# A change to a kernel

A Trainium2 kernel in raw Bass. Each change is traced through the code before it is run; then its result is given, and at the end why.

## The inputs

From the reference program:

~~~python
D_MODEL = 1024
BATCH = 1
SEQ = 512
DEPTH = 1
GRID_W = 64
CTX_LEN = 256
EPS = 1e-6
NA_HEADS = 8
HEAD_DIM = 64
NA_WIDTH = NA_HEADS * HEAD_DIM
NA_ROWS = 8
NA_COLS = 16
ROPE_THETA = 10000.0
SSD_HEADS = 8
SSD_HEAD_DIM = 64
SSD_WIDTH = SSD_HEADS * SSD_HEAD_DIM
SSD_GROUPS = 2
SSD_STATE = 128
SSD_CONV = 3
SSD_CHUNK = 128
GN = SSD_GROUPS * SSD_STATE
XBC_WIDTH = SSD_WIDTH + 2 * GN
MIX_WIDTH = NA_WIDTH + SSD_WIDTH
IN_WIDTH = 3 * NA_WIDTH + SSD_WIDTH + XBC_WIDTH + 2 * SSD_HEADS
D_FF = 2816
FFN_CONV = 3
N_MIXERS = 2
ATT_Q_HEADS = 16
ATT_KV_HEADS = 4
ATT_GROUP = ATT_Q_HEADS // ATT_KV_HEADS
ATT_HEAD_DIM = 64
WINDOW = 128
ATT_BLOCK = 128
REL_BUCKETS = 32
REL_MAX_DIST = 128
RET_HEADS = 4
RET_QK_DIM = D_MODEL // RET_HEADS
RET_V_DIM = 2 * RET_QK_DIM
RET_CHUNK = 128
ROPE_BASE = 10000.0
FFN_HIDDEN = -(-8 * D_MODEL // (3 * 256)) * 256
_drawn_inputs = setup_inputs
def setup_inputs(seed=0):
    out = dict(first_inputs(seed))
    for name, value in second_inputs(seed + 1).items():
        if name != "x":
            out[name + "_2"] = value
    return out
def setup_inputs(seed=0):
    import zlib
    import numpy as np
    out = dict(_drawn_inputs(seed))
    spreads = {}
    factors = {'ctx': 17.372,
     'rpb': 7.085,
     'ssd_conv_b': 8.0,
     'ssd_d': 8.0,
     'ffn_conv_b': 8.0,
     'att_sink_2': 8.0,
     'mix_norm_pre_2': 4.493,
     'mix_norm_post_2': 3.291,
     'ffn_norm_pre_2': 3.019,
     'ffn_norm_post_2': 4.415,
     'c_ctx': 5.075}
    for name, (base, spread) in spreads.items():
        noise = np.random.default_rng([zlib.crc32(name.encode()), seed]).standard_normal(out[name].shape)
        drawn = base * np.exp(spread * noise) if base else spread * noise
        out[name] = __import__('jax').numpy.asarray(drawn.astype(out[name].dtype))
    for name, factor in factors.items():
        out[name] = (out[name] * factor).astype(out[name].dtype)
    return out
~~~

## The kernel

This version passes the check below. Parts that the changes do not touch are left out, as marked.

~~~python
from contextlib import ExitStack
import concourse.bass as bass
import numpy as np
from concourse import mybir
ALU = mybir.AluOpType
ACT = mybir.ActivationFunctionType
F32 = mybir.dt.float32
F32R = mybir.dt.float32r
AX_X = mybir.AxisListType.X
P = 128
D = 1024
DC = D // P
S = 512
CTX = 256
ROWS = 8
# ... lines 16 to 44 left out
for _n, _w in [("ident", 128), ("trif", 128), ("trib", 128), ("ones", 128), ("mean", 128), ("mean512", 128), ("eps", 1), ("epseps", 1)]:
# ... lines 46 to 54 left out
A_HIN, A_XW, A_STATE, A_XDT, A_CS, A_CB, A_E = 2048, [23040, 24576], 1024, 0, 10240, 14336, 22016
# ... lines 56 to 72 left out
def build(nc, T):
    es = ExitStack()
    with es:
# ... lines 76 to 89 left out
        small = sb("small", [P, 1024])
        cdec = sb("chunk_decay", [P, 96])
        ysq_buf = sb("y_squares", [P, S])
        wdt_hi, wdt_lo = sb("w_dt_hi", [P, DC * 16], F32R), sb("w_dt_lo", [P, DC * 16], F32R)
        with nc.sbuf_tensor("arena", [P, ARENA], F32) as arena:
            pass
        sb("arena_start", [P, A_OVER])
        over = sb("arena_rounded", [P, 16384], F32R)
        sb("arena_end", [P, ARENA - A_OVER - 16384])
        def view(tensor, at, *dims):
            v = tensor[:, at:at + int(np.prod(dims))]
            if len(dims) == 2:
                return v.rearrange("p (a b) -> p a b", b=dims[1])
            if len(dims) == 3:
                return v.rearrange("p (a b c) -> p a b c", b=dims[1], c=dims[2])
            return v
        def view4(tensor, at, a, b, c):
            return tensor[:, at:at + a * b * c].rearrange("p (a b c) -> p a b c", b=b, c=c)
        def A(at, *dims):
            return view(arena, at, *dims)
        def par_(name, rows=P):
            return par[0:rows, PCOL[name][0]:PCOL[name][0] + PCOL[name][1]]
        def con_(name):
            return con[:, CCOL[name][0]:CCOL[name][0] + CCOL[name][1]]
        ident, trif, trib, ones = con_("ident"), con_("trif"), con_("trib"), con_("ones")
        conv = par_("conv").rearrange("p (t n) -> p t n", t=4)
        fconv = par_("fconv").rearrange("p (t n) -> p t n", t=4)
        silu_c, mod1, gain1 = view(small, 0, DC, 2), view(small, 16, 16, 2), view(small, 48, DC, 2)
        modb = view(small, 64, 32)
        gain2 = view(small, 96, DC)
        mod2 = view(small, 104, 48)
        silu_c2, gain3, gain4 = view(small, 152, DC), view(small, 160, DC), view(small, 168, DC)
        post1, post2 = view(small, 176, DC), view(small, 184, DC)
        neg_max, row_sum, row_inv, sink_e = (view(small, 192 + 16 * k, 16) for k in range(4))
        neg_a = small[:, 368:384]
        neg_sink, sink_in, ctx_top = view(small, 256, 16), view(small, 272, 16), view(small, 288, 16)
        dtok = view(small, 520, 6, 32)
        cscol = view(small, 712, 2, 48)
        tmp48 = view(small, 808, 2, 48)
        wend = view(small, 904, 2, 48)
        par_in, con_in, x_in, ctx_in, wdt_in, x_again, cs_in, con2_in = map(sem, (
            "par_in", "con_in", "x_in", "ctx_in", "wdt_in", "x_again", "cs_in", "con2_in"))
        raw_in = [sem(f"raw_in{s}") for s in range(2)]
        ada_in = [sem(f"ada_in{s}") for s in range(2)]
        row_in = [sem(f"row_in{s}") for s in range(4)]
        hi_done, lo_done = sem("hi_done"), sem("lo_done")
        half_used = sem("half_used")
        tile_free = sem("tile_free")
        rot_done = sem("rot_done")
        ctx_done, ctx_free = sem("ctx_done"), sem("ctx_free")
        silu_done, ada_used = sem("silu_done"), sem("ada_used")
        row_done, row_out, modt_done, mod_ready = sem("row_done"), sem("row_out"), sem("modt_done"), sem("mod_ready")
        dve_ch = sem("dve_chain")
        sq_done, sq_used, mean_done = sem("sq_done"), sem("sq_used"), sem("mean_done")
        xn_done, aff_done, h_low = sem("xn_done"), sem("aff_done"), sem("h_low")
        hctx_high, hctx_low = sem("hctx_high"), sem("hctx_low")
        tap_done, tap_silu = sem("tap_done"), sem("tap_silu")
        dt_done, dt_act, dt_dve = sem("dt_done"), sem("dt_act"), sem("dt_dve")
        tr_done, tr_out = sem("tr_done"), sem("tr_out")
        row1_done, row1_out, modb_ready = sem("row1_done"), sem("row1_out"), sem("modb_ready")
        brow_done, brow_sb, brow_out, copies_out = sem("brow_done"), sem("brow_sb"), sem("brow_out"), sem("copies_out")
        bias_in, bias2_in = sem("bias_in"), [sem(f"bias2_in{s}") for s in range(2)]
        qk_high = sem("qk_high")
        down_free = sem("down_free")
        low_chunks_read = sem("low_chunks_read")
        g_hi, g_split = sem("g_hi"), sem("g_split")
        out_done = sem("out_done")
        xrt_ps, xrt_out, prow_ps, prow_out = sem("xrt_ps"), sem("xrt_out"), sem("prow_ps"), sem("prow_out")
        o_done, o_sq, o_bias, o_root, o_inv, o_scaled = map(sem, ("o_done", "o_sq", "o_bias", "o_root", "o_inv", "o_scaled"))
        add_left, add_right, x_left, x_right, x_bias, x_root, x_inv, xn_left, xn_right = map(sem, (
            "add_left", "add_right", "x_left", "x_right", "x_bias", "x_root", "x_inv", "xn_left", "xn_right"))
        at1 = {n: sem(f"att1_{n}") for n in ("zero", "scores", "top", "nmax", "probs", "rinv", "norm", "ptr", "pt", "pv", "ohi", "olo")}
# ... lines 162 to 168 stand in the diff
        row_slot = [ada[:, 0:BLK], ada[:, BLK:], A(A_ACC1, BLK), A(A_ACC1 + BLK, BLK)]
        X, XR, HC = A(A_X, DC, S), A(A_XR, DC, S), A(A_HCTX, DC, CTX)
        row1, row2 = A(A_ROW1, 1024), A(A_ROW2, 1024)
        HID = A(A_HID, FC, S)
        q1, kT, kcT, vcT = view4(arena, A_QT, 4, 2, S), A(A_KT, 4, S), A(A_KCT, 4, CTX), A(A_VCT, 4, CTX)
        xsT, xscT, bT, bcT, cT, zT = (A(A_XST, 4, S), A(A_XSCT, 4, CTX), A(A_BT, 2, S), A(A_BCT, 2, CTX),
                                      A(A_CT, 2, S), A(A_ZT, 4, S))
        vkey, vctx, xtok, btok = A(A_VKEY, 8, 512), A(A_VCTX, 2, 512), A(A_XTOK, 6, 512), A(A_BTOK, 6, 256)
        cosT, sinT, tmp = A(A_COS, S), A(A_SIN, S), A(A_TMP, 4, 512)
        mask = ada[:, 3072:3840].rearrange("p (v r c) -> p v r c", v=3, r=8)
        bias_w = ada[:, 0:3072].rearrange("p (r h c) -> p r h c", h=NA_HEADS, r=8)
        dtraw, dt_col = arena[0:16, A_DTRAW:A_DTRAW + S + CTX], [view(ysq_buf, 96 * k, 6, 16) for k in range(4)]
        onehot, negrow, brow = (arena[0:32, A_CON2:A_CON2 + 512], arena[0:16, A_CON2 + 512:A_CON2 + 1024],
                                arena[0:16, A_CON2 + 1024:A_CON2 + 1536])
        hc_hi, hc_lo = view(over, A_HCH - A_OVER, DC, CTX), view(over, A_HCH - A_OVER + DC * CTX, DC, CTX)
        aside = {b: (over[:, at:at + BLK], over[:, at + BLK:at + 2 * BLK]) for b, at in A_ASIDE.items()}
        def high_aside(act, b):
            act.wait_ge(raw_in[b % 2], 16 * (b // 2 + 1))
            nc.scalar.activation(aside[b][0], w_raw[b % 2][:], ACT.Copy).then_inc(hi_done, 1)
        def low_aside(pool, b):
            pool.wait_ge(hi_done, b + 1)
            for q in range(4):
                part = slice(q * 512, q * 512 + 512)
                last = nc.gpsimd.tensor_tensor(aside[b][1][:, part], w_raw[b % 2][:, part], aside[b][0][:, part], ALU.subtract)
            last.then_inc(lo_done, 1)
        def load_ada(eng, src, c, off=0):
            eng.wait_ge(ada_used, c - 1 + off)
            s = c % 2
            eng.dma_start(ada[:, s * BLK:(s + 1) * BLK], src).then_inc(ada_in[s], 16)
        def load_block(sp, b, off=0):
            if b >= 2 or not isinstance(off, int):
                sp.wait_ge(lo_done, (b - 1) + off)
            src = T["w"][bass.ds(b + off, 1)].rearrange("a p n -> p (a n)")
            sp.dma_start(w_raw[b % 2][:], src).then_inc(raw_in[b % 2], 16)
        def high(act, b, off=0, used=None):
            act.wait_ge(raw_in[b % 2], 16 * (b // 2 + 1) + off * 8)
            if b >= 2:
                act.wait_ge(half_used, 2 * (b - 1 if used is None else used) + 2 * off)
            nc.scalar.activation(w_hi[b % 2][:], w_raw[b % 2][:], ACT.Copy).then_inc(hi_done, 1)
        def low(pool, b, off=0, used=None):
            pool.wait_ge(hi_done, b + 1 + off)
            if b >= 2:
                pool.wait_ge(half_used, 2 * (b - 1 if used is None else used) + 2 * off)
            for q in range(4):
                part = slice(q * 512, q * 512 + 512)
                last = nc.gpsimd.tensor_tensor(w_lo[b % 2][:, part], w_raw[b % 2][:, part], w_hi[b % 2][:, part], ALU.subtract)
            last.then_inc(lo_done, 1)
        def chunk_products(b, ft, bank, k, first=0, final=DC - 1):
            hi, lo = (w[b % 2][:, :].rearrange("p (f k n) -> p f k n", f=2, k=DC) for w in (w_hi, w_lo))
            for m, (w, x) in enumerate(((hi, h_hi), (hi, h_lo), (lo, h_hi))):
                last = nc.tensor.matmul(bank[:, :], w[:, ft, k, :], x[:, k, :], start=k == first and m == 0, stop=k == final and m == 2)
            return last
        def products(pe, b, ft, bank, off=0):
            if ft == 0:
                pe.wait_ge(lo_done, b + 1 + off)
            for k in range(DC):
                last = chunk_products(b, ft, bank, k)
            last.then_inc(half_used, 1)
        def lead(pe, b, h_from, between=None):
            pe.wait_ge(lo_done, b + 1)
            for k in range(DC):
                pe.wait_ge(h_low, h_from + k + 1)
                for ft in (0, 1):
                    last = chunk_products(b, ft, ps[ft], k)
                    if k == DC - 1:
                        last.then_inc(half_used, 1)
            if between:
                between()
            pe.wait_ge(lo_done, b + 2)
            for ft in (0, 1):
                for k in range(DC):
                    last = chunk_products(b + 1, ft, ps[2 + ft], k)
                last.then_inc(half_used, 1)
        def down_products(pe, b, off, gslot, bank_free=None):
            pe.wait_ge(lo_done, b + 1 + off)
            hi, lo = (w[b % 2][:, :].rearrange("p (k f n) -> p k f n", k=2, f=DC) for w in (w_hi, w_lo))
            def product(k, f):
                for m, (w, x) in enumerate(((hi, h_hi), (hi, h_lo), (lo, h_hi))):
# ... lines 247 to 286 left out
        def squares(act, r, c, src, buf, n=S, scale=1.0):
# ... lines 288 to 290 left out
            nc.scalar.activation(buf[:, k % 2, 0:n], src, ACT.Square, scale=scale).then_inc(sq_done, 1)
# ... lines 292 to 303 left out
        def mean(pe, r, buf, bank, n=S):
            pe.wait_ge(sq_used, 8 * r + 8)
            s = buf[:, 2, 0:n] if r != 1 else tmp[:, 3, 0:n]
            for t in range(n // P):
                last = nc.tensor.matmul(ps[bank][:, t:t + 1], s[:, t * P:(t + 1) * P], con_("mean")[:, 0:1], start=True, stop=True)
            last.then_inc(mean_done, 1)
        def mean_head(pe, r, buf, bank):
            pe.wait_ge(sq_used, 8 * r + 7)
            for t in range(4):
                nc.tensor.matmul(ps[bank][:, t:t + 1], buf[:, 2, t * P:(t + 1) * P], con_("mean")[:, 0:1], start=t == 0, stop=False)
        def mean_last(pe, r, buf, bank):
            pe.wait_ge(sq_done, 8 * r + 8)
            for t in range(4):
                last = nc.tensor.matmul(ps[bank][:, t:t + 1], buf[:, 1, t * P:(t + 1) * P], con_("mean")[:, 0:1], start=False, stop=t == 3)
# ... lines 318 to 322 left out
        def root(act, r, bank, n=S, eps="eps"):
# ... lines 324 to 328 left out
        def spread(pe, r, bank, n=S, of=None):
# ... lines 330 to 332 left out
            for t in range(n // P):
                last = nc.tensor.matmul(ps[bank][:, t * P:(t + 1) * P], col[:, t:t + 1].to_broadcast([P, P]), ident, start=True, stop=True)
            return last
        def affine(act, m, gain, shift, xn, hb, aside=None, turned=None):
            for c in range(DC):
# ... lines 338 to 340 left out
                nc.scalar.activation(h_hi[:, c, :], src, ACT.Identity, bias=shift(c), scale=gain(c))
                if k >= 2:
                    act.wait_ge(h_low, k - 1)
                nc.scalar.activation(hb[:, c % 2, :], src, ACT.Identity, bias=shift(c),
                                     scale=gain(c)).then_inc(aff_done, 1)
# ... lines 346 to 375 left out
        for t in range(4):
            for half in range(2):
                TR.append(([v_win[t][:, f, 128 * half:128 * half + 128] for f in range(4)], vkey[:, 2 * t + half, :]))
# ... lines 379 to 434 left out
        def out1(G, odd):
            j, t = G // 4, G % 4
            rows, at = slice(64 * odd, 64 * odd + 64), 128 * odd
            hi, lo = (h[rows, j:j + 1, :].rearrange("p a (r t c) -> p (a t) r c", r=ROWS, t=4)[:, t] for h in (h_hi, h_lo))
            return hi, lo, ps[7][rows, at:at + 128].rearrange("p (r c) -> p r c", r=ROWS)
        def attention1_act(act, turns):
            s = at1
            def exp(G, odd):
# ... lines 443 to 446 left out
                nc.scalar.activation(prob1[u % 4], ps[SCORE1[u % 3]][:, :], ACT.Exp, scale=-1.0, bias=neg_max[:, u % 16:u % 16 + 1],
# ... lines 448 to 457 left out
            def out_high(G):
                act.wait_ge(s["pv"], G + 1)
                for odd in range(2):
                    hi, lo, src = out1(G, odd)
                    nc.scalar.activation(hi, src, ACT.Copy).then_inc(s["ohi"], 1)
# ... lines 463 to 472 left out
        def attention1_dve(dve, turns):
            s = at1
            def top(G, odd):
# ... lines 476 to 482 left out
                nc.vector.tensor_tensor_reduce(out=local, in0=local, in1=bias_w[:, :, 2 * j + odd, at:at + 32], scale=-1.0,
# ... lines 484 to 489 left out
            def out_low(G):
                for odd in range(2):
                    dve.wait_ge(s["ohi"], 2 * G + odd + 1)
                    hi, lo, src = out1(G, odd)
                    nc.vector.tensor_tensor(lo, src, hi, ALU.subtract).then_inc(s["olo"], 1)
# ... lines 495 to 522 left out
        def span2(G):
            g, t = G // 4, G % 4
            lo, hi = max(t - 1, 0), min(t + 1, 3) + 1
            return g, t, lo, hi
# ... lines 527 to 531 left out
        def attention2_pe(pe, ahead):
            s = at2
            def scores(G, hq):
                g, t, lo, hi = span2(G)
# ... lines 536 to 538 left out
                for part in range(2):
                    last = nc.tensor.matmul(ps[SCORE2[u % 3]][:, 0:128 * (hi - lo)], q2[:, 4 * g + hq, t * 128:(t + 1) * 128],
                                            k2[:, g, part, lo * 128:hi * 128], start=part == 0, stop=part == 1)
                last.then_inc(s["scores"], 1)
            def turn(G, hq):
                g, t, lo, hi = span2(G)
# ... lines 545 to 549 left out
                for kb in range(hi - lo):
# ... lines 551 to 553 left out
            def weigh(G):
                g, t, lo, hi = span2(G)
# ... lines 556 to 559 left out
                for odd in range(2):
                    for kb in range(hi - lo):
                        last = nc.tensor.matmul(ps[7][64 * odd:64 * odd + 64, 0:256], vtok2[:, lo + kb, g, :],
                                                pt2[:, G % 2, kb, 256 * odd:256 * odd + 256], start=kb == 0, stop=kb == hi - lo - 1)
# ... lines 564 to 587 left out
        def attention2_act(act, ahead):
            s = at2
            def exp(G, hq):
                g, t, lo, hi = span2(G)
# ... lines 592 to 595 left out
                w = 128 * (hi - lo)
                nc.scalar.activation(prob2[:, u % 8, 0:w], ps[SCORE2[u % 3]][:, 0:w], ACT.Exp, scale=-1.0, bias=neg_max[:, u % 16:u % 16 + 1],
                                     accum_out=row_sum[:, u % 16:u % 16 + 1]).then_inc(s["probs"], 1)
            def copy(G, hq):
                g, t, lo, hi = span2(G)
# ... lines 601 to 604 left out
                n = hi - lo
# ... lines 606 to 614 left out
            for G in range(NG + 2):
# ... lines 616 to 630 left out
                if G < NG:
                    exp(G, 3)
                    act.wait_ge(s["sinkin"], G + 1)
                    nc.scalar.activation(sink_e[:, four], sink_in[:, four], ACT.Exp).then_inc(s["sinke"], 1)
        def attention2_dve(dve, link, ahead):
            s = at2
            if ahead:
                link(nc.vector.tensor_scalar(neg_sink, par_("sink"), -1.0, None, ALU.mult))
            def top(G, hq):
                g, t, lo, hi = span2(G)
                u, w, off = 4 * G + hq, 128 * (hi - lo), (1 - (t - lo)) * 128
# ... lines 642 to 645 left out
                nc.vector.tensor_tensor_reduce(out=ps[SCORE2[u % 3]][:, 0:w], in0=ps[SCORE2[u % 3]][:, 0:w], in1=b2[:, g % 2, hq, off:off + w], scale=-1.0,
# ... lines 647 to 653 left out
            def inverse(G):
                four = slice(4 * (G % 4), 4 * (G % 4) + 4)
                dve.wait_ge(s["sinke"], G + 1)
                link(nc.vector.tensor_tensor(row_sum[:, four], row_sum[:, four], sink_e[:, four], ALU.add))
# ... lines 658 to 662 left out
            def copy(G):
                g, t, lo, hi = span2(G)
                u, n = 4 * G + 3, hi - lo
# ... lines 666 to 690 left out
        def attention2_pool(pool):
            s = at2
            for G in range(NG):
                g, t, lo, hi = span2(G)
                pool.wait_ge(s["rinv"], G + 1)
                for hq in range(4):
                    u, w = 4 * G + hq, 128 * (hi - lo)
                    nc.gpsimd.tensor_scalar(prob2[:, u % 8, 0:w], prob2[:, u % 8, 0:w], row_inv[:, u % 16:u % 16 + 1], 1.0,
                                            ALU.mult, ALU.mult).then_inc(s["norm"], 1)
                if G in (8, 9, 10, 11):
                    if G == 8:
                        pool.wait_ge(hi_done, B_O + 2)
                    part = slice((G - 8) * 512, (G - 8) * 512 + 512)
                    last = nc.gpsimd.tensor_tensor(w_lo[0][:, part], w_raw[0][:, part], w_hi[0][:, part], ALU.subtract)
                    if G == 11:
                        last.then_inc(lo_done, 1)
        hin = A(A_HIN, 8, 512)
        state0, xw = A(A_STATE, 2, 512), [A(at, 512) for at in A_XW]
        decay = [view(ada, 1024 * u, 8, 128) for u in range(4)]
        x_dt = [A(A_XDT + 512 * u, 512) for u in range(4)]
        c_exp = [A(A_CS + 1024 * u, 8, 128) for u in range(4)]
        cbm = [A(A_CB + 512 * u, 4, 128) for u in range(2)]
        ex = [A(A_E + 1024 * u, 8, 128) for u in range(2)]
        y_root = small[:, 1004:1008]
        y_sq = ysq_buf[:, :].rearrange("p (f n) -> p f n", f=4)
        ORDER = [[4, 5, 0, 1, 2], [5, 4, 3, 2, 1]]
        AFTER = [[None, 0, 1, 2, 3], [None, 3, 2, 1, 0]]
        tri = [trif, trib]
        def heads(v):
            return v.rearrange("p (h q) -> p h q", h=8)
        def groups(v):
            return v.rearrange("p (g e) i -> p g e i", g=2)
        def chunk_of(v, c):
            return v[:, :, c * 128:(c + 1) * 128]
        def ssd_pool():
            pool = nc.gpsimd
            pool.wait_ge(sd["wend"], 3)
            for n in range(10):
                d, c = n % 2, ORDER[n % 2][n // 2]
                if n >= 2:
                    pool.wait_ge(sd["st"], n - 1)
                w = wend[:, d, c * 8:(c + 1) * 8].unsqueeze(2).to_broadcast([P, 8, 64])
                nc.gpsimd.tensor_tensor(heads(xw[d]), heads(xtok[:, c, :]), w, ALU.mult).then_inc(sd["xw"], 1)
            for n in range(8):
                c, d = n // 2, n % 2
                pool.wait_ge(sd["e"], n + 1)
                if n == 0:
                    pool.wait_ge(at1["pv"], NG)
                if n >= 4:
                    pool.wait_ge(sd["y"], c - 1)
                cfac = chunk_of(cT, c).unsqueeze(2).to_broadcast([P, 2, 4, 128])
                nc.gpsimd.tensor_tensor(groups(c_exp[n % 4]), groups(ex[d]), cfac, ALU.mult).then_inc(sd["bcf"], 1)
                dtc = dtok[:, c, 8 * d:8 * d + 8].unsqueeze(2).to_broadcast([P, 8, 64])
                nc.gpsimd.tensor_tensor(heads(x_dt[n % 4]), heads(xtok[:, c, :]), dtc, ALU.mult).then_inc(sd["m"], 1)
                if n >= 3 and d == 1:
                    y_gate(pool, c - 1)
            y_gate(pool, 3)
        def y_gate(pool, c):
            pool.wait_ge(sd["yf"], c + 1)
            nc.gpsimd.tensor_tensor(chunk_of(xsT, c), chunk_of(xsT, c), chunk_of(zT, c), ALU.mult).then_inc(sd["yz"], 1)
        def ssd_pe(pe):
            for n in range(10):
                d, k = n % 2, n // 2
                pe.wait_ge(sd["xw"], n + 1)
                if n >= 2:
                    pe.wait_ge(sd["stf"], n - 1)
                for g in range(2):
                    last = nc.tensor.matmul(ps[5 + d][:, g * 256:(g + 1) * 256], btok[:, ORDER[d][k], g * 128:(g + 1) * 128],
                                            xw[d][:, g * 256:(g + 1) * 256], start=True, stop=True)
                last.then_inc(sd["st"], 1)
            def sums(c):
                if c:
                    pe.wait_ge(sd["cb"], 2 * c)
                for g in range(2):
                    last = nc.tensor.matmul(ps[0][:, g * 128:(g + 1) * 128], chunk_of(bT, c)[:, g], chunk_of(cT, c)[:, g],
                                            start=True, stop=True)
                last.then_inc(sd["cb"], 1)
# ... lines 768 to 774 stand in the diff
                                                col.to_broadcast([P, P]), tri[d], start=True, stop=True)
                    last.then_inc(sd["bc"], 1)
            def outputs(c):
                pe.wait_ge(sd["m"], 2 * c + 2)
                pe.wait_ge(sd["cbf"], 2 * c + 2)
                if c >= 2:
                    pe.wait_ge(sd["yf"], c - 1)
                for h in range(HEADS):
                    hp, hh = h // 2, h % 2
                    out = ps[5 + c % 2][64 * hh:64 * hh + 64, hp * 128:(hp + 1) * 128]
                    cols = slice(h * 64, h * 64 + 64)
                    for d in range(2):
                        u = 2 * (c % 2) + d
                        nc.tensor.matmul(out, hin[:, 4 * d + c, cols], c_exp[u][:, h, :], start=d == 0, stop=False)
                        last = nc.tensor.matmul(out, x_dt[u][:, cols], decay[u][:, h, :], start=False, stop=d == 1)
                last.then_inc(sd["y"], 1)
            def y_mean(c):
                pe.wait_ge(sd["sq"], c + 1)
                for f in range(4):
                    last = nc.tensor.matmul(ps[7][:, c:c + 1], y_sq[:, f, :], con_("mean512")[:, 0:1], start=f == 0, stop=f == 3)
                last.then_inc(sd["mean"], 1)
            sums(0)
            pe.wait_ge(sd["stf"], 10)
            def lead_half(k):
                for n in range(4):
                    chunk_products(B_OUT + n // 2, n % 2, ps[n], k)
            for c in range(3):
                sums(c + 1)
                outputs(c)
            pe.wait_ge(at1["olo"], 2 * NG)
            y_mean(0)
# ... lines 806 to 812 stand in the diff
            outputs(3)
            y_mean(2)
            lead_half(2)
            y_mean(3)
            lead_half(3)
        def y_spread(pe):
            pe.wait_ge(sd["root"], 2)
            for t in range(4):
                last = nc.tensor.matmul(ps[7][:, t * P:(t + 1) * P], y_root[:, t:t + 1].to_broadcast([P, P]), ident, start=True, stop=True)
            last.then_inc(sd["root"], 1)
        def ssd_act(act):
            for n in range(9):
                if n < 8:
                    c, d = n // 2, n % 2
                    act.wait_ge(sd["bc"], n + 1)
                    if n >= 2:
                        act.wait_ge(sd["bcf"], n - 1)
                    for half in range(2):
                        last = nc.scalar.activation(ex[d][:, 4 * half:4 * half + 4, :].rearrange("p a b -> p (a b)"),
# ... lines 832 to 838 stand in the diff
            sqrt_table()
            y_squares(act, 2)
            y_squares(act, 3)
            act.wait_ge(sd["mean"], 4)
            nc.scalar.activation(y_root, ps[7][:, 0:4], ACT.Sqrt, bias=con_("eps")).then_inc(sd["root"], 1)
            for hp in range(4):
                act.wait_ge(sd["yn"], hp + 1)
                nc.scalar.activation(h_hi[:, 4 + hp, :], xsT[:, hp, :], ACT.Copy).then_inc(sd["hi"], 1)
        def y_squares(act, c):
            act.wait_ge(sd["yz"], c + 1)
            if c:
                act.wait_ge(sd["mean"], c)
            nc.scalar.activation(y_sq, chunk_of(xsT, c), ACT.Square).then_inc(sd["sq"], 1)
        def ssd_dve(dve, link):
            for n in range(10):
                d, k, c = n % 2, n // 2, ORDER[n % 2][n // 2]
                new = state0[:, d, :] if k == 0 else hin[:, 4 * d + AFTER[d][k], :]
                if k:
                    old = state0[:, d, :] if k == 1 else hin[:, 4 * d + AFTER[d][k - 1], :]
                    dec = cdec[:, c * 16 + 8 * d:c * 16 + 8 * d + 8].unsqueeze(2).to_broadcast([P, 8, 64])
                    dve.wait_ge(sd["stf"], n - 1)
                    link(nc.vector.tensor_tensor(heads(new), heads(old), dec, ALU.mult))
                dve.wait_ge(sd["st"], n + 1)
                if k:
                    nc.vector.tensor_tensor(new, new, ps[5 + d][:, :], ALU.add).then_inc(sd["stf"], 1)
                else:
                    nc.vector.tensor_copy(new, ps[5 + d][:, :]).then_inc(sd["stf"], 1)
            dve.wait_ge(sd["stf"], 10)
            def exponents(n):
                c, d = n // 2, n % 2
                if d == 0:
                    dve.wait_ge(sd["cb"], 2 * c + 1)
                    if c >= 2:
                        dve.wait_ge(sd["cbf"], n - 2)
                    for e in range(2):
                        last = nc.vector.tensor_tensor(cbm[c % 2][:, 2 * e:2 * e + 2, :],
                                                       ps[0][:, 0:256].rearrange("p (g i) -> p g i", g=2),
                                                       tri[e].unsqueeze(1).to_broadcast([P, 2, 128]), ALU.mult)
                    last.then_inc(sd["cb"], 1)
                dve.wait_ge(sd["e"], n + 1)
                if n >= 4:
                    dve.wait_ge(sd["y"], c - 1)
                for half in range(2):
# ... lines 882 to 894 stand in the diff
                    dst = xsT[:, f, c * 128:(c + 1) * 128]
                    last = nc.vector.scalar_tensor_tensor(out=dst, in0=dst, scalar=par_("d")[:, f:f + 1],
                                                          in1=ps[5 + c % 2][:, f * 128:(f + 1) * 128], op0=ALU.mult, op1=ALU.add)
                last.then_inc(sd["yf"], 1)
            exponents(0)
            for n in range(8):
                if n % 2:
                    factors(n)
                    if n < 7:
                        exponents(n + 1)
                    if n >= 3:
                        y_out(n // 2 - 1)
                else:
                    exponents(n + 1)
                    factors(n)
            y_out(3)
            dve.wait_ge(sd["root"], 1)
            nc.vector.reciprocal(y_root, y_root).then_inc(sd["root"], 1)
            dve.wait_ge(sd["root"], 3)
            for hp in range(5):
                if hp < 4:
                    nc.vector.scalar_tensor_tensor(out=xsT[:, hp, :], in0=xsT[:, hp, :], scalar=par_("ssdnorm")[:, hp:hp + 1],
                                                   in1=ps[7][:, :], op0=ALU.mult, op1=ALU.mult).then_inc(sd["yn"], 1)
                if hp:
                    dve.wait_ge(sd["hi"], hp)
                    nc.vector.tensor_tensor(h_lo[:, 3 + hp, :], xsT[:, hp - 1, :], h_hi[:, 3 + hp, :], ALU.subtract)\
                        .then_inc(sd["lo"], 1)
        @block.sync
        def _(sp):
            sp.dma_start(par[:], T["par"]).then_inc(par_in, 16)
            for k in range(8):
                if k >= 4:
                    sp.wait_ge(ada_used, k - 3)
                sp.dma_start(row_slot[k % 4], T["ada1"][k]).then_inc(row_in[k % 4], 16)
                if k == 1:
                    sp.dma_start(con[:], T["con"]).then_inc(con_in, 16)
                    sp.dma_start(wdt[:], T["wdt"]).then_inc(wdt_in, 16)
                if k == 3:
                    sp.dma_start(X, T["x"].rearrange("p (c n) -> p c n", c=DC)).then_inc(x_in, 16)
                if k == 5:
                    sp.dma_start(HC, T["ctx"].rearrange("p (c n) -> p c n", c=DC)).then_inc(ctx_in, 16)
            load_block(sp, 0)
            load_block(sp, 1)
            load_ada(sp, T["ada1"][8], 8)
            load_ada(sp, T["ada1"][9], 9)
            sp.dma_start(arena[:, A_COS:A_COS + 1024], T["cs"]).then_inc(cs_in, 16)
            sp.wait_ge(h_low, 8)
            sp.dma_start(arena[0:32, A_CON2:A_CON2 + 1024], T["con2"]).then_inc(con2_in, 16)
            load_block(sp, 2)
            load_block(sp, 3)
            sp.wait_ge(brow_sb, 1)
            sp.dma_start(brow_dram, brow).then_inc(brow_out, 16)
            for b in range(4, 12):
                load_block(sp, b)
            sp.wait_ge(ada_used, 24)
            for r in range(ROWS):
                sp.dma_start(ada[16 * r:16 * r + 16, 0:3072], T["rpb"][:, (7 - r) * NA_HEADS * WT:(15 - r) * NA_HEADS * WT]).then_inc(bias_in, 16)
            sp.dma_start(ada[:, 3072:3840], T["mask"]).then_inc(bias_in, 16)
            for b in range(12, 16):
                load_block(sp, b)
            src = bass.AP(tensor=brow_dram.tensor, offset=0, ap=[[512, QH], [0, P], [1, 512]])
            sp.wait_ge(brow_out, 16)
            sp.dma_start(copies_dram, src).then_inc(copies_out, 16)
            sp.wait_ge(sd["y"], 4)
            sp.dma_start(XR, T["x"].rearrange("p (c n) -> p c n", c=DC)).then_inc(x_again, 16)
            with sp.Fori(0, 11) as i:
                for u in range(2):
                    load_block(sp, B_UP + u, 2 * i)
                    load_ada(sp, T["ada2"][bass.ds(u + 2 * i, 1)].rearrange("a p n -> p (a n)"), 24 + u, 2 * i)
            for u in range(2):
                load_block(sp, B_DOWN + u)
# ... lines 966 to 1051 left out
        def _(pe):
            pe.wait_ge(silu_done, 1)
            for k in range(8):
# ... lines 1055 to 1058 left out
                if k == 5:
                    pe.wait_ge(con_in, 16)
                    mean(pe, 0, SQ1, 4)
                if k == 6:
                    spread(pe, 0, 4).then_inc(scale_out, 1)
            mean(pe, 1, SQ1, 5, CTX)
# ... lines 1065 to 1070 left out
            for k in range(DC):
                last = nc.tensor.matmul(ps[2 + k // 4][:, k % 4 * P:(k % 4 + 1) * P], silu_c[:, k, 0:1].to_broadcast([P, P]), ident,
                                        start=True, stop=True)
            last.then_inc(row1_done, 1)
            def ctx_product(n, off=0):
                hi, lo = (w[(n // 2) % 2][:, :].rearrange("p (f k n) -> p f k n", f=2, k=DC) for w in (w_hi, w_lo))
                if n >= 2:
                    pe.wait_ge(ctx_free, n - 1 + off)
                for k in range(DC):
                    if n == 0 and k % 2 == 0:
                        pe.wait_ge(hctx_low, k // 2 + 1)
                    for m, (w, x) in enumerate(((hi, hc_hi), (hi, hc_lo), (lo, hc_hi))):
# ... lines 1083 to 1216 left out
            for k in range(4, DC):
                pe.wait_ge(sd["lo"], k - 3)
# ... lines 1219 to 1222 left out
            for k in range(DC):
                last = nc.tensor.matmul(ps[5 + k // 4][:, k % 4 * P:(k % 4 + 1) * P], silu_c2[:, k:k + 1].to_broadcast([P, P]), ident,
# ... lines 1225 to 1241 left out
            for t in range(4):
                last = nc.tensor.matmul(ps[4][:, 4 + t:5 + t], SQF[:, 2, t * P:(t + 1) * P], con_("mean")[:, 0:1], start=True, stop=True)
# ... lines 1244 to 1266 left out
            for j in range(4):
                pe.wait_ge(xrt_out, (5, 6, 8, 8)[j])
                for f in range(4):
                    at = 4 * (j % 2) + f
                    last = nc.tensor.matmul(ps[4 + j][:, f * P:(f + 1) * P], (post1, post2)[j // 2][:, at:at + 1].to_broadcast([P, P]), ident,
# ... lines 1272 to 1366 left out
        def _(act):
# ... lines 1368 to 1377 left out
            root(act, 0, 4)
# ... lines 1379 to 1387 left out
            root(act, 1, 5, CTX)
# ... lines 1389 to 1393 left out
            for c in range(DC):
                nc.scalar.activation(hc_hi[:, c, :], HC[:, c, :], ACT.Identity, bias=mod1[:, c, 1:2], scale=gain1[:, c, 1:2]).then_inc(hctx_high, 1)
                act.wait_ge(hctx_high, 2 * c + 1)
                nc.scalar.activation(HC[:, c, :], HC[:, c, :], ACT.Identity, bias=mod1[:, c, 1:2],
                                     scale=gain1[:, c, 1:2]).then_inc(hctx_high, 1)
            taps = 0
            for n, (kind, j) in enumerate(KINDS):
# ... lines 1401 to 1407 left out
                if kind in ("xs", "b", "c"):
# ... lines 1409 to 1412 left out
                    for dst, src, buf, made, summed in todo:
# ... lines 1414 to 1417 left out
                        nc.scalar.activation(buf, src, ACT.Identity, bias=conv[:, 3, m:m + 1],
                                             scale=conv[:, 1, m:m + 1]).then_inc(tap_done, 1)
# ... lines 1420 to 1432 left out
                if kind == "z" and j == 1:
                    nc.scalar.activation(neg_a, par_("alog"), ACT.Exp).then_inc(dt_act, 1)
                    act.wait_ge(dt_dve, 1)
                    nc.scalar.activation(dt_col[1], dt_col[1], ACT.Exp).then_inc(dt_act, 1)
# ... lines 1437 to 1461 left out
                if kind == "q" and j == 1:
                    act.wait_ge(sd["col"], 1)
                    nc.scalar.activation(wend, tmp48, ACT.Exp).then_inc(sd["wend"], 1)
                    nc.scalar.activation(cdec[:, :], ps[5][:, 96:192], ACT.Exp).then_inc(sd["wend"], 1)
# ... lines 1466 to 1471 left out
            def gate(b0, f0, conv_taps, u, i=0):
# ... lines 1473 to 1475 left out
                if conv_taps:
                    j = 2 * i + u
                    nc.scalar.activation(buf, bank[:, :], ACT.Identity, bias=fconv[:, 3, bass.ds(j, 1)],
                                         scale=fconv[:, 1, bass.ds(j, 1)]).then_inc(tap_done, 1)
# ... lines 1480 to 1534 left out
            root(act, 2, 4)
# ... lines 1536 to 1538 left out
            def both_squares(f):
                act.wait_ge(down_free, f + 1)
                squares(act, 3, f, XR[:, f, :], SQ2, scale=final_eps[:, f:f + 1])
# ... lines 1542 to 1548 left out
            root(act, 3, 4, eps="epseps")
# ... lines 1550 to 1555 left out
            def qk_highs(n):
# ... lines 1557 to 1561 left out
                else:
                    for k in range(2):
                        last = nc.scalar.activation(q2[0:64, 2 * (n - 4) + k, :], ps[n % 4][64 * k:64 * k + 64, :], ACT.Copy, scale=0.125)
# ... lines 1565 to 1599 left out
            def y_statistic(q, t):
# ... lines 1601 to 1607 left out
                nc.scalar.activation(y_inverse[:, t:t + 1], y_part[:, 2 * t + 1:2 * t + 2], ACT.Sqrt, bias=y_mean[:, t:t + 1],
                                     scale=1.0 / D).then_inc(o_root, 1)
            def x_statistic(t):
# ... lines 1611 to 1614 left out
                nc.scalar.activation(x_inverse[:, t:t + 1], x_part[:, 2 * t:2 * t + 1], ACT.Sqrt, bias=x_mean[:, t:t + 1],
                                     scale=1.0 / D).then_inc(x_root, 1)
                act.wait_ge(x_inv, t + 1)
                nc.scalar.activation(XN[:, t, 512:D], XRT[:, t, 512:D], ACT.Copy, scale=x_inverse[:, t:t + 1]).then_inc(xn_right, 1)
# ... lines 1619 to 1643 left out
        def _(dve):
            link = Chain(dve, dve_ch)
            def add_ada1(c):
                s = c % 2
                dve.wait_ge(ada_in[s], 16 * (c // 2 - 3))
                for f in range(2):
                    at, src = 2 * (c - 8) + f, ada[:, s * BLK + f * D:s * BLK + (f + 1) * D]
                    last = nc.vector.tensor_tensor_reduce(out=src, in0=src, in1=row1, scale=1.0, scalar=par_("adab")[:, 16 + at:17 + at],
                                                          op0=ALU.mult, op1=ALU.add, accum_out=modb[:, at:at + 1])
                last.then_inc(ada_used, 1)
            def add_ada2(j, off=0):
                s = j % 2
                dve.wait_ge(ada_in[s], 16 * ((24 + j) // 2 - 3) + 8 * off)
                for f in range(2):
                    src = ada[:, s * BLK + f * D:s * BLK + (f + 1) * D]
                    last = nc.vector.tensor_tensor_reduce(out=src, in0=src, in1=row2, scale=1.0, scalar=0.0, op0=ALU.mult,
# ... lines 1660 to 1664 left out
            def outer_taps(buf, src, w, m, n, done):
                link(nc.vector.scalar_tensor_tensor(out=buf[:, 1:n], in0=src[:, 0:n - 1], scalar=w[:, 0, m], in1=buf[:, 1:n],
# ... lines 1667 to 1679 left out
            link(nc.vector.tensor_tensor(mod1, ps[6][:, 0:32].rearrange("p (a b) -> p a b", b=2),
                                         par_("adab")[:, 0:16].unsqueeze(2).to_broadcast([P, 16, 2]), ALU.add))
            nc.vector.scalar_tensor_tensor(out=gain1, in0=mod1[:, 8:16, :], scalar=1.0,
                                           in1=par_("norm1").unsqueeze(2).to_broadcast([P, 8, 2]), op0=ALU.add,
                                           op1=ALU.mult).then_inc(mod_ready, 1)
            for c in range(DC):
                dve.wait_ge(aff_done, c + 1)
                nc.vector.tensor_tensor(h_lo[:, c, :], HB1[:, c % 2, :], h_hi[:, c, :], ALU.subtract).then_inc(h_low, 1)
                if c == 1:
                    dve.wait_ge(scale_out, 2)
                    nc.vector.tensor_tensor(HC, HC, ps[5][:, 0:CTX].unsqueeze(1).to_broadcast([P, DC, CTX]), ALU.mult).then_inc(hctx_scaled, 1)
# ... lines 1691 to 1701 left out
            def rope(src, dst, scale, turned=None):
                if turned is not None:
                    dve.wait_ge(rot_done, turned + 1)
                nc.vector.scalar_tensor_tensor(out=tmp[:, 0, :], in0=src[:, :], scalar=scale, in1=cosT, op0=ALU.mult, op1=ALU.mult)
                if turned is None:
                    for q in range(4):
                        to, of = slice(32 * q, 32 * q + 32), slice(32 * (q ^ 1), 32 * (q ^ 1) + 32)
                        last = nc.vector.scalar_tensor_tensor(out=tmp[to, 1, :], in0=src[of, :], scalar=scale, in1=sinT[to],
                                                              op0=ALU.mult, op1=ALU.mult)
                    link(last)
                    nc.vector.tensor_tensor(dst, tmp[:, 0, :], tmp[:, 1, :], ALU.add).then_inc(tile_free, 1)
                    return
                link(nc.vector.scalar_tensor_tensor(out=tmp[:, 1, :], in0=tmp[:, 2 + turned % 2, :], scalar=scale, in1=sinT,
# ... lines 1715 to 1720 left out
            def dt_step(j):
                r = dt_col
                if j == 0:
                    dve.wait_ge(sd["tr"], 1)
                    link(nc.vector.tensor_tensor(r[0], ps[4][:, 0:96].rearrange("p (c m) -> p c m", c=6),
                                                 par_("dtb").unsqueeze(1).to_broadcast([P, 6, 16]), ALU.add))
# ... lines 1727 to 1730 left out
                    link(nc.vector.tensor_scalar(r[3], r[2], -1.0, None, ALU.add))
                    nc.vector.tensor_tensor(r[1], r[1], r[3], ALU.subtract).then_inc(dt_dve, 1)
                elif j == 1:
                    dve.wait_ge(dt_dve, 3)
                    dve.wait_ge(dt_act, 4)
                    link(nc.vector.tensor_scalar(neg_a, neg_a, -1.0, None, ALU.mult))
                    link(nc.vector.reciprocal(r[2], r[2]))
                    link(nc.vector.tensor_tensor(r[1], r[1], r[2], ALU.mult))
                    link(nc.vector.tensor_tensor(r[3], r[3], r[1], ALU.add))
                    link(nc.vector.scalar_tensor_tensor(out=dtok[:, :, 0:16], in0=r[0], scalar=0.0, in1=r[3], op0=ALU.max, op1=ALU.add))
                    nc.vector.tensor_tensor(dtok[:, :, 16:32], dtok[:, :, 0:16], neg_a.unsqueeze(1).to_broadcast([P, 6, 16]), ALU.mult)\
                        .then_inc(sd["tok"], 1)
                elif j == 2:
                    dve.wait_ge(sd["cs"], 1)
                    link(nc.vector.tensor_copy(cscol, ps[5][:, 0:96].rearrange("p (d m) -> p d m", d=2)))
# ... lines 1746 to 1806 left out
            ssd_dve(dve, link)
# ... lines 1808 to 1832 left out
            with dve.Fori(0, 10) as i:
                link.loop(i, 2)
                gated(0, i)
                gated(1, i)
                link.end(10)
# ... lines 1838 to 1841 left out
            def down_dve(g0, with_ada):
# ... lines 1843 to 1850 left out
                if with_ada:
# ... lines 1852 to 1854 left out
                    link(nc.vector.scalar_tensor_tensor(out=gain3, in0=mod2[:, 8:16], scalar=1.0, in1=par_("mixpre"), op0=ALU.add, op1=ALU.mult))
# ... lines 1856 to 1879 left out
            for n in range(12):
                if n == 11:
                    attention2_dve(dve, link, True)
# ... lines 1883 to 1902 left out
            attention2_dve(dve, link, False)
            def add_row(q, t, post):
# ... lines 1905 to 1912 left out
                for h in range(2):
                    half = slice(512 * h, 512 * h + 512)
                    nc.vector.scalar_tensor_tensor(out=turn_sum[:, t % 2, half], in0=ps[2 * t + h][:, :], scalar=y_inverse[:, t:t + 1],
                                                   in1=post[:, half], op0=ALU.mult, op1=ALU.mult).then_inc(o_scaled, 1)
                dve.wait_ge(o_scaled, 2 * q + 2)
                nc.vector.tensor_tensor(XRT[:, t, 512:D], XRT[:, t, 512:D], turn_sum[:, t % 2, 512:D], ALU.add).then_inc(add_right, 1)
            def right_square(t):
                dve.wait_ge(add_right, t + 1)
                right = XRT[:, t, 512:D]
                nc.vector.tensor_tensor_reduce(out=turn_sum[:, t % 2, 512:D], in0=right, in1=right, scale=1.0, scalar=0.0, op0=ALU.mult,
# ... lines 1923 to 2060 left out
~~~

## The check

Each version is built for the chip and then run in the instruction-level simulator with its race detector on. The run must end, and the outputs must be finite and agree with the reference within bounds. A version can fail by a data race, a semaphore race, a deadlock, NaN or inf, wrong values, a read of memory that it has not written, or a refusal by the build. The simulator fills memory that was never written with NaN and refuses most reads of bytes that still belong to an earlier tile.

## Change 1, to the kernel above

~~~diff
--- before.py
+++ after.py
@@ -162,7 +162,7 @@
         at2 = {n: sem(f"att2_{n}") for n in ("scores", "nmax", "probs", "sinkin", "sinke", "rinv", "norm",
                                               "ptr", "pt_act", "pt_dve", "pv", "ohi", "olo")}
         sd = {n: sem(f"ssd_{n}") for n in ("tr", "tok", "cs", "col", "wend", "xw", "st", "stf", "cb", "cbf", "bc",
-                                           "dmin", "dexp", "e", "bcf", "m", "y", "yf", "yz", "sq", "mean", "root", "yn", "hi", "lo")}
+                                           "diff", "dexp", "e", "bcf", "m", "y", "yf", "yz", "sq", "mean", "root", "yn", "hi", "lo")}
         brow_dram = nc.dram_tensor("bias_rows", (16, 512), F32, kind="Internal").ap()
         copies_dram = nc.dram_tensor("bias_copies", (16, P, 512), F32, kind="Internal").ap()
         block = es.enter_context(nc.Block())
@@ -768,7 +768,7 @@
                 for d in range(2):
                     n = 2 * c + d
                     if n >= 2:
-                        pe.wait_ge(sd["dmin"], n - 1)
+                        pe.wait_ge(sd["diff"], n - 1)
                     for h in range(HEADS):
                         col = dtok[:, c, 16 + 8 * d + h:17 + 8 * d + h]
                         last = nc.tensor.matmul(ps[1 + 2 * d + h // 4][:, (h % 4) * 128:(h % 4 + 1) * 128],
@@ -806,7 +806,7 @@
             pe.wait_ge(lo_done, B_OUT + 2)
             pe.wait_ge(sd["cb"], 8)
             pe.wait_ge(sd["e"], 8)
-            pe.wait_ge(sd["dmin"], 8)
+            pe.wait_ge(sd["diff"], 8)
             lead_half(0)
             y_mean(1)
             lead_half(1)
@@ -832,7 +832,7 @@
                                                     ps[1 + 2 * d + half][:, :], ACT.Exp)
                     last.then_inc(sd["e"], 1)
                 if n:
-                    act.wait_ge(sd["dmin"], n)
+                    act.wait_ge(sd["diff"], n)
                     nc.scalar.activation(decay[(n - 1) % 4], decay[(n - 1) % 4], ACT.Exp).then_inc(sd["dexp"], 1)
                 if n >= 6 and n % 2 == 0:
                     y_squares(act, n // 2 - 3)
@@ -882,13 +882,15 @@
                     col = cscol[:, d, c * 8 + 4 * half:c * 8 + 4 * half + 4].unsqueeze(2).to_broadcast([P, 4, 128])
                     last = nc.vector.tensor_tensor(decay[n % 4][:, 4 * half:4 * half + 4, :],
                                                    ps[1 + 2 * d + half][:, :].rearrange("p (h i) -> p h i", h=4), col, ALU.subtract)
-                link(last)
-                nc.vector.tensor_scalar(decay[n % 4], decay[n % 4], 0.0, None, ALU.min).then_inc(sd["dmin"], 1)
+                last.then_inc(sd["diff"], 1)
             def factors(n):
                 c, d = n // 2, n % 2
                 dve.wait_ge(sd["dexp"], n + 1)
-                cb = cbm[c % 2][:, 2 * d:2 * d + 2, :].unsqueeze(2).to_broadcast([P, 2, 4, 128])
-                nc.vector.tensor_tensor(groups(decay[n % 4]), groups(decay[n % 4]), cb, ALU.mult).then_inc(sd["cbf"], 1)
+                for g in range(2):
+                    cb = cbm[c % 2][:, 2 * d + g, :].unsqueeze(1).to_broadcast([P, 4, 128])
+                    half = decay[n % 4][:, 4 * g:4 * g + 4, :]
+                    last = nc.vector.scalar_tensor_tensor(out=half, in0=half, scalar=1.0, in1=cb, op0=ALU.min, op1=ALU.mult)
+                last.then_inc(sd["cbf"], 1)
             def y_out(c):
                 dve.wait_ge(sd["y"], c + 1)
                 for f in range(4):
~~~

### Trace

1. Hunks in order.
 - Semaphore list: `"dmin"` becomes `"diff"`.
 - `sums`: the PE wait before rewriting banks `ps[1+2d+h//4]` uses the new name.
 - `ssd_pe`, before `lead_half(0)`: the wait for 8 uses the new name.
 - `ssd_act`: the wait before the in-place `ACT.Exp` on `decay[(n-1)%4]` uses the new name.
 - `exponents`/`factors`: the `link(last)` and the `ALU.min` pass with 0.0 go; the second subtraction increments `diff`. The factor multiply becomes two `scalar_tensor_tensor` instructions, min 1.0 then times `cb`, the second incrementing `cbf`.

2. Semaphore name. The printed uses are `sums`, the `lead_half` gate, `ssd_act` and `exponents`, and all four are changed. The dictionary keeps one semaphore in that place. Printed code holds no remaining `sd["dmin"]`.

3. Counts. `exponents(n)` runs once for n = 0..7: `exponents(0)`, then n=0 issues 1, n=1 issues 2, n=2 issues 3, n=3 issues 4, up to n=6 issuing 7. So `diff` ends at 8.
 ACT trip n waits for `diff >= n`: trip 1 needs exponents(0), trip 4 needs exponents(3), trip 8 needs exponents(7). PE at n=2 waits for 1, at n=7 for 6. Each wait is met by the same trip as before, and every increment comes from VectorE in queue order. No semaphore ambiguity appears.

4. Does one increment on the second subtraction cover the first half? Both halves are VectorE instructions on one strict FIFO queue, which the Trainium skill states for that engine. The loop has always carried only `last` onward: formerly `link(last)` guarded a min that read both halves, 1024 columns. The same completion now guards ACT's read of all eight heads.

5. PSUM reuse. PE rewrites banks 1,2 (d=0) or 3,4 (d=1) at n after `diff >= n-1`, that is after exponents(n-2). That step's subtractions read those banks and began after `dve.wait_ge(sd["e"], n+1)`, so ACT's `ex` read of the banks is finished too. The removed min did not touch PSUM, so signalling one instruction earlier exposes nothing there. ACT and VectorE stay separated on a bank by `e`. `lead_half(0)` writes `ps[0..3]` after `cb` 8, `e` 8 and `diff` 8; the last reader of banks 1..4 is exponents(7), covered.

6. Does the removed `link(last)` carry another ordering, such as `cbm` written in exponents(n) and read in factors(n)? For n=0: two `cbm` multiplies, two subtractions, `diff`=1. ACT trip 1 waits for `diff >= 1`, exponentiates `decay[0]`, `dexp`=1; `factors(0)` waits for `dexp >= 1`. The `cbm` writes precede the incrementing subtraction in the VectorE queue, so the path through ACT orders them. For n=1, `cbm` is from exponents(0), covered by the same route with `dexp >= 2`. For n=6 the `cbm[1]` rewrite waits for `cbf >= 4`, meaning factors(0..3); chunk 1's reads are those of factors 2 and 3. Closed.

7. Does the removed link cover `decay` reuse? At n=4, `decay[0]` is rewritten after `y >= c-1 = 1`, so PE has finished `outputs(0)`. PE in turn waited for `cbf >= 2`. At n=7, `decay[3]` waits for `y >= 2`, outputs(1). The ordering does not run through the chain. The body of `Chain` is left out; a removed call takes its own increment and wait together.

8. New factor operands. `cbm` views are [P,4,128]; `cbm[c%2][:, 2d+g, :]` is [P,128], `unsqueeze(1)` broadcast to [P,4,128]. The half `decay[n%4][:, 4g:4g+4, :]` is [P,4,128]. The earlier grouping `p (g e) i` with g=2 sent heads 0..3 to g=0 and 4..7 to g=1: same pairing. For n=7: d=1, indices 2 and 3 of `cbm[1]`, in range. All operands are FP32 in SBUF, start at partition 0, and the instruction form with an immediate scalar already appears in `dt_step` (`scalar=0.0, op0=ALU.max`). Two SBUF inputs share their start quadrant. In-place `out=in0` is elementwise over identical patterns.

9. Does `cbf` still count one per n? Only `last` increments: 8 in total. PE's `outputs(c)` waits for 2c+2. Half g=0 finishes before half g=1 in the queue. Half g=1 writes other columns, so there is no hazard between the two.

10. Value question: exp(min(d,0)) against min(exp(d),1). Exp is monotone and exp(0)=1, so both agree up to rounding. On masked positions `cb` is exactly 0 from `tri`, so the product is 0 whenever the clamped factor is finite.

11. Overflow question: masked positions have d > 0, and ACT now exponentiates them raw. Up to 127 steps of dt·|A| accumulate inside a chunk; a sum above about 88.7 makes FP32 exp infinite. The Trainium skill gives exp's special result for a +Inf input as +Inf; a saturated large input is also at worst +Inf. `ALU.min` with 1.0 runs before the multiply, so inf becomes 1, then 1·0 = 0, and inf·0 never forms. Nothing else reads `decay` between the Exp and the min: PE waits for `cbf`.

12. Does an infinite intermediate occur or get refused? The distributions of `alog`, `dtb` and the dt weights are not printed, so the size of the sum cannot be formed. The stated check asks for finite outputs. Should the simulator also object to an infinity written by ACT, a large decay sum would fail there; the printed lines do not settle this.

13. Weighing. Orders, counts and shapes all close. The riskiest new access is ACT's Exp over unclamped `decay`: ordered by `act.wait_ge(sd["diff"], n)`, and made harmless by `op0=ALU.min` ahead of `op1=ALU.mult`. The forecast is a pass, with the residual risk an infinity on the way in the masked triangle.

Verdict before the run: it passes the check (chance of passing: 64 in 100).

### Result

The version produced NaN or inf.

~~~text
NonfiniteError: dt.float32@ada_ring_set:[[4096, 128], [1, 1024]]_acted has 704 nonfinite elements, 0.537109375%
~~~

## Trying a fix

Step 12 left this open. The message's pattern, row 4096, 128 partitions, 1024 columns, is one `decay` slot in `ada`; 704 of 131072 is its 0.537109375%. ACT's Exp writes them before `factors` clamps. The bound must precede Exp; fused per-head subtract/min supplies it without the removed link or pass.

~~~diff
--- before.py
+++ after.py
@@ -879,8 +879,7 @@
                 if n >= 4:
                     dve.wait_ge(sd["y"], c - 1)
-                for half in range(2):
-                    col = cscol[:, d, c * 8 + 4 * half:c * 8 + 4 * half + 4].unsqueeze(2).to_broadcast([P, 4, 128])
-                    last = nc.vector.tensor_tensor(decay[n % 4][:, 4 * half:4 * half + 4, :],
-                                                   ps[1 + 2 * d + half][:, :].rearrange("p (h i) -> p h i", h=4), col, ALU.subtract)
+                for h in range(HEADS):
+                    last = nc.vector.tensor_scalar(decay[n % 4][:, h, :], ps[1 + 2 * d + h // 4][:, (h % 4) * 128:(h % 4 + 1) * 128],
+                                                   cscol[:, d, c * 8 + h:c * 8 + h + 1], 0.0, ALU.subtract, ALU.min)
                 last.then_inc(sd["diff"], 1)
             def factors(n):
~~~

Every Exp input on `decay` is now at most 0, so no output overflows, and masked products remain 0. The eight slices match the PE's bank and column layout; only the last increments `diff`, still once per n. New risks are the one-column `cscol` operand mixed with an immediate and eight instructions sharing one completion. `attention2_pool` already mixes such operands, and `y_out` already signals only its last instruction. A race hidden by the early stop is a smaller remaining risk. Chance of passing: 88 in 100.

The patched version passed the check.

The pass confirms that bounding the Exp inputs removes the non-finite values and that one increment after eight slices suffices here; the patched version was not run on a chip. The patch cures the fault. It gives up the two wide subtractions for eight narrow ones, but keeps the clamp out of a separate pass and the link away. The min with 1.0 in `factors` stays, though it now has almost nothing to bound.

## Why change 1 failed

The rule that decides the case is the check's, as the message applies it: the result of an ACT activation (`_acted` in the message) must itself be finite, not only the final output. Before the change, the `ALU.min` with 0.0 ahead of Exp kept it at most about 1.

On a chip the later min with 1.0, then the product with the masked `cb` of 0, would by fp32 arithmetic give 0, so probably only the checker objects (an inference, not run).

The trace in hindsight. Step 11 reached the right place, "masked positions have d > 0, and ACT now exponentiates them raw", and named the threshold. It then closed the question on the final product. That answers whether the output is finite, not whether a non-finite value is ever written.

Step 12 then treated an objection to the intermediate infinity as a mere possibility and leaned on the demand for finite outputs. The check's list of failures names "NaN or inf" without limiting it to the outputs, so an infinity written by ACT had to be counted as a possible failure.

The size of the sums could not be formed from the printed inputs. Still, the code showed the clamp placed between the subtraction and the Exp, and the diff moved it past the Exp. Step 13's phrase "made harmless by `op0=ALU.min` ahead of `op1=ALU.mult`" repeats the same slip. The results do not contradict the order and count checks of steps 2 to 9, which the patched version still relies on.

To carry over. When a change moves a clamp from before an exponential to after it, check whether the exponential's own output can overflow: under this check an infinity on the way fails, even if a later min and a multiply by zero would remove it.
